# A change to a kernel

A Trainium2 kernel in raw Bass for eight cores. Each change is traced through the code before it is run; then its result is given, and at the end why.

## The inputs

From the reference program:

~~~python
D_MODEL = 1024
BATCH = 1
SEQ = 1024
DEPTH = 1
HEAD_DIM = D_MODEL // 16
ATTN_HEADS = 8
ATTN_KV_HEADS = 2
ATTN_GROUP = ATTN_HEADS // ATTN_KV_HEADS
ATTN_WIDTH = ATTN_HEADS * HEAD_DIM
KV_WIDTH = ATTN_KV_HEADS * HEAD_DIM
WINDOW = 128
BLOCK = 128
ROPE_THETA = 10000.0
POOL_WINDOWS = (2, 4, 8, 16)
POOL_GROUPS = 4
POOL_WIDTH = D_MODEL - ATTN_WIDTH
POOL_CH = POOL_WIDTH // POOL_GROUPS
MIX_WIDTH = ATTN_WIDTH + POOL_WIDTH
IN_WIDTH = ATTN_WIDTH + 2 * KV_WIDTH + POOL_WIDTH
PEER_HEADS = 8
PEER_N_KEYS = 128
PEER_N_EXPERTS = PEER_N_KEYS * PEER_N_KEYS
PEER_TOPK = 16
PEER_QDIM = 256
PEER_HALF = PEER_QDIM // 2
PEER_CHUNK = 128
DEEPNORM_ALPHA = (2.0 * DEPTH) ** 0.25
DEEPNORM_BETA = (8.0 * DEPTH) ** -0.25
LN_EPS = 1e-5
kernel_name = "hybrid_swa_sink_pool_peer_deepnorm_adaln"
_drawn_inputs = setup_inputs
def setup_inputs(seed: int = 0) -> dict:
    key = jax.random.key(seed)
    ks = jax.random.split(key, 20)
    def nrm(k, shape, s):
        return jax.random.normal(k, shape, jnp.float32) * s
    col_scale = jnp.concatenate([
        jnp.ones((ATTN_WIDTH + KV_WIDTH,), jnp.float32),
        jnp.full((KV_WIDTH + POOL_WIDTH,), DEEPNORM_BETA, jnp.float32)])
    return {
        "x": nrm(ks[0], (BATCH, SEQ, D_MODEL), 1.0),
        "c": nrm(ks[1], (BATCH, D_MODEL), 1.0),
        "w_ada": nrm(ks[2], (DEPTH, D_MODEL, 6 * D_MODEL), 0.1 * D_MODEL ** -0.5),
        "b_ada": nrm(ks[3], (DEPTH, 6 * D_MODEL), 0.02),
        "w_in": nrm(ks[4], (DEPTH, D_MODEL, IN_WIDTH), D_MODEL ** -0.5) * col_scale,
        "attn_sinks": nrm(ks[5], (DEPTH, ATTN_HEADS), 1.0),
        "w_pool": nrm(ks[6], (DEPTH, POOL_GROUPS, POOL_CH, POOL_CH), POOL_CH ** -0.5),
        "pool_scale": 1.0 + nrm(ks[7], (DEPTH, POOL_WIDTH), 0.02),
        "w_out": nrm(ks[8], (DEPTH, MIX_WIDTH, D_MODEL), DEEPNORM_BETA * MIX_WIDTH ** -0.5),
        "ln1_g": 1.0 + nrm(ks[9], (DEPTH, D_MODEL), 0.02),
        "ln1_b": nrm(ks[10], (DEPTH, D_MODEL), 0.02),
        "w_pq": nrm(ks[11], (DEPTH, D_MODEL, PEER_HEADS * PEER_QDIM), D_MODEL ** -0.5),
        "peer_k1": nrm(ks[12], (DEPTH, PEER_N_KEYS, PEER_HALF), PEER_HALF ** -0.5),
        "peer_k2": nrm(ks[13], (DEPTH, PEER_N_KEYS, PEER_HALF), PEER_HALF ** -0.5),
        "peer_u": nrm(ks[14], (DEPTH, PEER_N_EXPERTS, D_MODEL), D_MODEL ** -0.5),
        "peer_v": nrm(ks[15], (DEPTH, PEER_N_EXPERTS, D_MODEL), DEEPNORM_BETA),
        "ln2_g": 1.0 + nrm(ks[16], (DEPTH, D_MODEL), 0.02),
        "ln2_b": nrm(ks[17], (DEPTH, D_MODEL), 0.02),
    }
def setup_inputs(seed=0):
    import zlib
    import numpy as np
    out = dict(_drawn_inputs(seed))
    spreads = {}
    factors = {'attn_sinks': 8.0, 'pool_scale': 3.447, 'ln2_g': 2.86, 'ln2_b': 2.874}
    for name, (base, spread) in spreads.items():
        noise = np.random.default_rng([zlib.crc32(name.encode()), seed]).standard_normal(out[name].shape)
        drawn = base * np.exp(spread * noise) if base else spread * noise
        out[name] = __import__('jax').numpy.asarray(drawn.astype(out[name].dtype))
    for name, factor in factors.items():
        out[name] = (out[name] * factor).astype(out[name].dtype)
    return out
~~~

## The kernel

This version passes the check below. Parts that the changes do not touch are left out, as marked.

~~~python
from contextlib import ExitStack
import concourse.bass as bass
from concourse import mybir
ALU = mybir.AluOpType
ACT = mybir.ActivationFunctionType
AX = mybir.AxisListType
F32 = mybir.dt.float32
U32 = mybir.dt.uint32
CORES = 8
P = 128
D = 1024
DC = D // P
NB = 512
HD = 64
HALF = HD // 2
HEADS, KV_HEADS = 8, 2
QW, KVW = HEADS * HD, KV_HEADS * HD
ROTATED = HEADS + KV_HEADS
POOLS = (2, 4, 8, 16)
PG = len(POOLS)
PW = D - QW
QKV_W = QW + 2 * KVW
IN_W = QKV_W + PW
PEER_HEADS, KEYS, TOPK = 8, 128, 16
HALF_Q = 128
STEPS = PEER_HEADS * TOPK
FIRST = 2
ALPHA = 2.0 ** 0.25
EPS = 1e-5
NEG = -1e30
LOWEST = -3.0e38
RECTS = ((0, 2, 16), (2, 5, 5), (5, 8, 2), (8, 16, 1))
CAND = sum((a1 - a0) * w for a0, a1, w in RECTS)
SHIFT1, SCALE1, GATE1, SHIFT2, SCALE2, GATE2 = range(6)
KIND_ORDER = (SCALE1, SHIFT1, GATE1, SCALE2, SHIFT2, GATE2)
PIECE_J = 2
PIECES = DC // PIECE_J
ROWS = ("ln1_g", "ln1_b", "ln2_g", "ln2_b", GATE1, SCALE2, SHIFT2, GATE2)
ROW = {name: n for n, name in enumerate(ROWS)}
C_IDENT = 0
C_COUNT = C_IDENT + P
C_WIDTH = C_COUNT + CAND
M_MASK = 0
M_BAND = M_MASK + 2 * P
M_COS = M_BAND + PG * 2 * P
M_SIN = M_COS + 2 * HALF
M_WIDTH = M_SIN + 2 * HALF
PREV, OWN = 0, 1
OUT_PARTS = (slice(0, 5 * P), slice(5 * P, D))
SLOT = 2 * D
TILE = P // 2
PAIRED = (PEER_HEADS - 1) * TOPK
FOLD_AT = PAIRED + 6
HOT = 16
PER_SLOT = 2
HOT_SLOTS = HOT // PER_SLOT
RING = 14
UP, PICK, DOWN, MOD = "up", "pick", "down", "modulation"
UP_AFTER = (7, 7, 13, 19, 23, 29, 33, 39)
DOWN_AFTER = tuple(k | 1 for k in range(101, 101 + 2 * HOT_SLOTS, 2))
MOD_AFTER = (91, 93, 95, 97)
GATE_AT = MOD_AFTER[-1] + 3
EARLY_ROUTES = 2
ROUTE_AFTER = dict(zip(range(EARLY_ROUTES, PEER_HEADS), (4, 12, 20, 28, 36, 44)))
SHARE_AFTER = {h: k + 4 for h, k in ROUTE_AFTER.items()}
HALVES_AFTER, TURN_AT, SPREAD_FROM = 50, 53, 55
PAIRS_BY_QUERY = {6: 2, 7: 2}
PICKS_BY_QUERY = 2 * sum(PAIRS_BY_QUERY.values())
SOFT_BY_QUERY = {3: 0, 5: 1}
GELU_AT = UP_AFTER[-1] + 3
BATCH, GROUP = 4, 32
BATCHES, GROUPS, PER_GROUP = P // BATCH, P // GROUP, GROUP // BATCH
ROW_BUFS = 6
WEIGHT_LAG = 3
COLD = float(KEYS * KEYS)
def ring_order():
    order = [(UP, n) for n, k in enumerate(UP_AFTER) if k < 0]
    for k in range(STEPS):
        order.append((PICK, k))
        order += [(UP, n) for n, after in enumerate(UP_AFTER) if after == k]
        order += [(DOWN, n) for n, after in enumerate(DOWN_AFTER) if after == k]
        order += [(MOD, n) for n, after in enumerate(MOD_AFTER) if after == k]
    return order
ORDER = ring_order()
TURN = {event: n for n, event in enumerate(ORDER)}
def arrived(turn):
    return 16 * sum({PICK: 1, MOD: 0}.get(ORDER[n][0], PER_SLOT) for n in range(turn % RING, turn + 1, RING))
def on_vector(kind, n):
    return kind in (SCALE1, SHIFT1, GATE1, SCALE2) or (kind == SHIFT2 and n < PIECES - 1)
def pieces_used(kind, n):
    order = [(k, m) for k in KIND_ORDER for m in range(PIECES) if on_vector(k, m) == on_vector(kind, n)]
    return order.index((kind, n)) + 1
class Chain:
    def __init__(self, eng, sem):
        self.eng, self.sem, self.n = eng, sem, 0
    def step(self, ins):
        ins.then_inc(self.sem, 1)
        self.n += 1
    def wait(self):
        self.eng.wait_ge(self.sem, self.n)
    def link(self, ins):
        self.step(ins)
        self.wait()
def build(nc, d):
    with ExitStack() as ctx:
        sb = lambda n, s, t=F32: ctx.enter_context(nc.sbuf_tensor(n, s, t))
        sem = lambda n: ctx.enter_context(nc.semaphore(n))
        early, win = sb("early", [P, 4 * SLOT]), sb("w_in_then_mix_then_wpq", [P, 5 * SLOT])
        wout, wada = sb("w_out_then_wpq", [P, 4 * SLOT]), sb("w_ada_pieces", [P, PIECES, PIECE_J, D])
        hT = early[:, 0:2048].rearrange("p (j t) -> p j t", j=DC)
        acc_a, acc_b, acc_c, acc_d = early[:, 2048:3072], early[:, 3072:4096], early[:, 6144:7168], early[:, 7168:8192]
        ln1 = early[:, 4096:6144].rearrange("p (a n) -> p a n", a=2)
        fold = early[:, 6144:8192].rearrange("p (a n) -> p a n", a=2)
        w_qkv, w_pin = (win[:, a:b].rearrange("p (j n) -> p j n", j=DC) for a, b in ((0, DC * QKV_W), (DC * QKV_W, DC * IN_W)))
        w_out = wout[:, :].rearrange("p (j n) -> p j n", j=DC)
        in_slot = [win[:, n * SLOT:(n + 1) * SLOT] for n in range(5)]
        out_slot = [wout[:, n * SLOT:(n + 1) * SLOT] for n in range(4)]
        ada_slot = [wada[:, n, :, :].rearrange("p j n -> p (j n)") for n in range(PIECES)]
        wpq = [s.rearrange("p (j n) -> p j n", j=DC) for s in (*ada_slot[0:3], *in_slot)]
        slots = [ada_slot[3], early[:, 3 * SLOT:4 * SLOT], *out_slot[0:2], *ada_slot[0:3], in_slot[0], *out_slot[2:4], *in_slot[1:5]]
        hot_w = early[:, 0:HOT * P].rearrange("p (c t) -> p c t", c=HOT)
        uT = early[:, HOT * P:HOT * P + 2 * D].rearrange("p (b j e) -> p b j e", b=2, j=DC)
        one_col = early[:, HOT * P:HOT * P + 2 * GROUP * HOT].rearrange("p (b t c) -> p b t c", b=2, t=GROUP)
        one_row = early[:, HOT * P + D:3 * SLOT].rearrange("p (b t e) -> p b t e", b=ROW_BUFS, t=BATCH)
        at = [0]
        def mix_buffer(width):
            at[0] += width
            return win[:, at[0] - width:at[0]]
        s_all = mix_buffer(HEADS * 2 * P).rearrange("p (h k) -> p h k", h=HEADS)
# ... lines 130 to 134 left out
        pT = mix_buffer(HEADS * 2 * P).rearrange("p (n t) -> p n t", t=P)
        mixT = mix_buffer(D).rearrange("p (j t) -> p j t", j=DC)
        pooledT = mix_buffer(PW)
        v = sb("v", [P, 2, KVW])
        const, mix_const = sb("const", [P, C_WIDTH]), sb("mix_const", [P, M_WIDTH])
        ident, count = const[:, C_IDENT:C_IDENT + P], const[:, C_COUNT:C_COUNT + CAND]
        c_col, c_act, c_rep = sb("c_col", [P, DC]), sb("c_act", [P, DC]), sb("c_rep", [P, DC, P])
        b_col, mod_col = sb("b_col", [P, 2, DC]), sb("mod_col", [P, 2, DC])
        rows, pick_row, ones = sb("rows", [len(ROWS), D]), sb("pick_row", [len(ROWS), len(ROWS), P]), sb("ones", [P, P])
        ln2, gate = sb("ln2", [P, 2, D]), sb("gate", [P, D])
        x, z, h2 = sb("x", [P, D]), sb("z", [P, D]), sb("h2", [P, D])
        h2T, keysT = sb("h2T", [P, DC, P]), sb("keysT", [P, 2, KEYS])
        sink, small, w_pool, pool_col = sb("sink", [P, HEADS]), sb("small", [P, 5, HEADS]), sb("w_pool", [P, PG, P]), sb("pool_col", [P, PG])
        stats, mv, rstd, power = sb("stats", [P, 2, 2, 6]), sb("mean_var", [P, 2, 2]), sb("rstd", [P, 2, 2]), sb("power", [P, 1])
        peer_qT, score = sb("peer_qT", [P, 2, 2, P]), sb("score", [P, PEER_HEADS, 2, KEYS])
        vals, keys_u, keys_f = sb("vals", [P, 2, TOPK]), sb("keys_u", [P, 2, TOPK], U32), sb("keys_f", [P, 2, TOPK])
        rest, cand, cand_rest, cand_e = sb("rest", [P, 2, KEYS]), sb("cand", [P, CAND]), sb("cand_rest", [P, CAND]), sb("cand_e", [P, CAND])
        top, pos_u, pos_f = sb("top", [P, TOPK]), sb("pos_u", [P, TOPK], U32), sb("pos_f", [P, TOPK])
        picked = z[:, 0:TOPK * CAND].rearrange("p (k n) -> p k n", k=TOPK)
        expert_f, expert_u = sb("expert_f", [P, PEER_HEADS, TOPK]), sb("expert_u", [P, STEPS], U32)
        last_u = sb("last_u", [P, 2], U32)
        soft, soft_sum, gates = sb("soft", [P, PEER_HEADS, TOPK]), sb("soft_sum", [P, PEER_HEADS, 2]), sb("gates", [P, STEPS])
        hid, act_u, weight, diag = sb("hid", [P, STEPS]), sb("act_u", [P, STEPS]), sb("weight", [P, STEPS]), sb("diag", [P, 4, P])
        tile_diag = diag[:, :, :].rearrange("p b (c t) -> p (b c) t", c=2)
# ... lines 159 to 162 left out
        turn_keys, square, key_of_rank, before = (z[:, n * P:(n + 1) * P] for n in range(4))
# ... lines 164 to 169 left out
        ps = ctx.enter_context(nc.psum_tensor("ps", [P, 8 * NB], F32))
        bank = lambda b, n=1: ps[:, b * NB:(b + n) * NB]
# ... lines 172 to 181 left out
        row_done, row_copied = sem("row_done"), sem("row_copied")
# ... lines 183 to 186 left out
        scores_done, s_ready, negm_ready, exp_done = sem("scores_done"), sem("s_ready"), sem("negm_ready"), sem("exp_done")
        rden_ready, probs_ready, pT_done, pT_ready = sem("rden_ready"), sem("probs_ready"), sem("pT_done"), sem("pT_ready")
        y_done, mixb_ready, pv_done, mixa_ready = sem("y_done"), sem("mixb_ready"), sem("pv_done"), sem("mixa_ready")
        gate_done, gate_ready, scale2_done, shift2_done = sem("gate_done"), sem("gate_ready"), sem("scale2_done"), sem("shift2_done")
        out_done, var_ready, rstd_ready, h2_ready = sem("out_done"), sem("var_ready"), sem("rstd_ready"), sem("h2_ready")
        h2_turned, h2T_ready, x1_ready = sem("h2_turned"), sem("h2T_ready"), sem("x1_ready")
        q_done, qT_ready, key_scores_done, score_ready = sem("q_done"), sem("qT_ready"), sem("key_scores_done"), sem("score_ready")
        top_ready, soft_done, route_ready, gates_ready = sem("top_ready"), sem("soft_done"), sem("route_ready"), sem("gates_ready")
        hid_ready, gelu_done, weight_ready, diag_ready = sem("hid_ready"), sem("gelu_done"), sem("weight_ready"), sem("diag_ready")
        gate2_in = [sem(f"gate2_in{n}") for n in range(PIECES)]
        slot_free, out_ready = sem("slot_free"), sem("out_ready")
        square_ready, norms_done, rank_ready, hot_keys_done, up_ready = sem("square_ready"), sem("norms_done"), sem("rank_ready"), sem("hot_keys_done"), sem("up_ready")
        u_turned, uT_ready, hot_hid_done, hot_gelu_done = sem("u_turned"), sem("uT_ready"), sem("hot_hid_done"), sem("hot_gelu_done")
        halves_ready, by_pick_turned, row_ones_ready = sem("halves_ready"), sem("by_pick_turned"), sem("row_ones_ready")
        spread_done, hot_w_ready, down_ready = sem("spread_done"), sem("hot_w_ready"), sem("down_ready")
        tile_ready, paired_copied = sem("tile_ready"), sem("paired_copied")
        dve_chain = sem("dve_chain")
        block = ctx.enter_context(nc.Block())
        @block.sync
        def _(sp):
            def load_kind(kind, first=0, end=PIECES):
                for n in range(first, end):
                    if kind != KIND_ORDER[0]:
                        before = KIND_ORDER[KIND_ORDER.index(kind) - 1]
                        sp.wait_ge(ada_by_dve if on_vector(before, n) else ada_by_pe, pieces_used(before, n))
                    sp.dma_start(wada[:, n, :, :], d["w_ada"][kind, n]).then_inc(ada_in[n], 16)
            sp.dma_start(c_col[:, :], d["c"]).then_inc(c_in, 16)
            load_kind(SCALE1)
            sp.dma_start(keysT[:, :, :], d["keysT"]).then_inc(keys_in, 16)
            load_kind(SHIFT1)
            sp.dma_start(b_col[:, :, :], d["b_col"]).then_inc(b_in, 16)
            sp.dma_start(hT[:, :, :], d["xT"]).then_inc(xT_in, 16)
            for n in range(PIECES):
                js = slice(n * PIECE_J, (n + 1) * PIECE_J)
                sp.dma_start(w_qkv[:, js, :], d["w_qkv"][n]).then_inc(w_qkv_in[n], 16)
            sp.dma_start(w_pin[:, :, :], d["w_pin"]).then_inc(w_pin_in, 16)
            for dst, name in ((mix_const[:, :], "mix_const"), (w_pool[:, :, :], "w_pool"), (pool_col[:, :], "pool_scale")):
                sp.dma_start(dst, d[name]).then_inc(mix_in, 16)
            sp.dma_start(sink[:, :], d["attn_sinks"].to_broadcast([P, HEADS])).then_inc(mix_in, 16)
            load_kind(GATE1)
            for n in range(2):
                js = slice(n * DC // 2, (n + 1) * DC // 2)
                sp.dma_start(w_out[:, js, :], d["w_out"][n]).then_inc(w_out_in, 16)
            load_kind(SCALE2)
            load_kind(SHIFT2)
            for h in range(PEER_HEADS):
                if h < 3:
                    sp.wait_ge(ada_by_dve, pieces_used(SHIFT2, h))
                elif h == 3:
                    sp.wait_ge(out_done, 1)
                sp.dma_start(wpq[h], d["w_pq"][h]).then_inc(wpq_in[h], 16)
            for n in range(PIECES):
                turn = TURN[MOD, n]
                sp.wait_ge(slot_free, turn - RING + 1)
                sp.dma_start(slots[turn % RING].rearrange("p (j n) -> p j n", j=PIECE_J), d["w_ada"][GATE2, n]).then_inc(gate2_in[n], 16)
            for n, cols in enumerate(OUT_PARTS):
                sp.wait_ge(out_ready, n + 1)
                sp.dma_start(d["out"][:, cols], z[:, cols]).then_inc(out_stored, 16)
            sp.wait_ge(out_stored, 16 * len(OUT_PARTS))
        @block.gpsimd
        def _(pool):
            nc.gpsimd.memset(ones[:, :], 1.0).then_inc(set_up, 1)
            nc.gpsimd.memset(power[:, :], -0.5).then_inc(set_up, 1)
            for n, (init, kind) in enumerate(((acc_c, GATE1), (acc_d, SCALE2), (h2[:, :], SHIFT2))):
                nc.gpsimd.memset(init, 0.0).then_inc(init_zero, 1)
                pool.wait_ge(init_zero, n + 1)
                pool.dma_start(init[0:1, :], d["rows"][ROW[kind]:ROW[kind] + 1, :]).then_inc(init_in, 16)
            pool.wait_ge(head_in, 32)
            nc.gpsimd.tensor_copy(pick_row[:, :, :], const[0:len(ROWS), 0:len(ROWS)].unsqueeze(2).to_broadcast([len(ROWS), len(ROWS), P])).then_inc(rep_ready, 1)
            pool.wait_ge(silu_done, 1)
            nc.gpsimd.tensor_copy(c_rep[:, :, :], c_act[:, :].unsqueeze(2).to_broadcast([P, DC, P])).then_inc(rep_ready, 1)
            pool.wait_ge(set_up, 2)
            def root(n):
                pool.wait_ge(var_ready, n + 1)
                nc.gpsimd.tensor_tensor(rstd[:, n, 0:1], rstd[:, n, 1:2], power[:, :], ALU.pow).then_inc(rstd_ready, 1)
            by_half = d["uv"].rearrange("e (a n) -> (e a) n", a=2)
            def slot_of(turn):
                if turn == 0:
                    pool.wait_ge(ada_by_pe, pieces_used(SHIFT2, PIECES - 1))
                elif turn == 1:
                    pool.wait_ge(x1_ready, 1)
                elif turn in (2, 3, 8, 9):
                    pool.wait_ge(out_done, 1)
                elif turn < 8:
                    pool.wait_ge(q_done, turn - 3)
                elif turn < RING:
                    pool.wait_ge(q_done, turn - 5)
                else:
                    pool.wait_ge(slot_free, turn - RING + 1)
                return turn % RING
            def gather_hot(turn, n, index):
                slot = slot_of(turn)
                for c in range(PER_SLOT):
                    pool.indirect_dma_start(slots[slot][:, c * D:(c + 1) * D], None, by_half,
                                            bass.IndirectOffsetOnAxis(ap=index[:, n * PER_SLOT + c:n * PER_SLOT + c + 1], axis=0),
                                            bounds_check=2 * KEYS * KEYS - 1, oob_is_err=False).then_inc(uv_in[slot], 16)
            def gather_pick(turn, k):
                if k % TOPK in (0, FIRST):
                    pool.wait_ge(route_ready, 2 * (k // TOPK) + (1 if k % TOPK == 0 else 2))
                slot = slot_of(turn)
                if k == STEPS - 1:
# ... lines 288 to 291 left out
                else:
                    pool.indirect_dma_start(slots[slot], None, d["uv"], bass.IndirectOffsetOnAxis(ap=expert_u[:, k:k + 1], axis=0),
                                            bounds_check=KEYS * KEYS - 1, oob_is_err=False).then_inc(uv_in[slot], 16)
            pool.wait_ge(up_ready, 1)
            gather_hot(TURN[UP, 0], 0, up_u)
            gather_hot(TURN[UP, 1], 1, up_u)
            root(0)
            for turn, (what, n) in enumerate(ORDER):
# ... lines 300 to 305 left out
                elif what == DOWN:
                    if n == 0:
                        pool.wait_ge(down_ready, 1)
                    gather_hot(turn, n, down_u)
            root(1)
        @block.scalar
        def _(act):
            copy = lambda dst, src, scale=1.0: nc.scalar.activation(dst, src, ACT.Copy, scale=scale)
            act.dma_start(const[:, :], d["const"]).then_inc(head_in, 16)
            act.dma_start(rows[:, :], d["rows"]).then_inc(head_in, 16)
            act.wait_ge(c_in, 16)
            nc.scalar.activation(c_act[:, :], c_col[:, :], ACT.Silu).then_inc(silu_done, 1)
            def norm_row(n):
                act.wait_ge(row_done, n + 1)
                copy((ln1, ln2)[n // 2][:, n % 2, :], bank(4 + 2 * (n % 2), 2)).then_inc(row_copied, 1)
            for n in range(4):
                norm_row(n)
            act.wait_ge(x_turned, 1)
            copy(x[:, :], bank(6, 2)).then_inc(x_ready, 1)
            act.wait_ge(rope_read, 1)
            copy(v[:, OWN, :], bank(1)[:, KVW:2 * KVW])
            copy(v[:, PREV, :], bank(3)[:, KVW:2 * KVW]).then_inc(v_ready, 1)
            act.wait_ge(qk_turned, 1)
            copy(qT[:, :, :], bank(5).rearrange("p (j t) -> p j t", t=P))
            copy(kT[:, :, :], bank(3)[:, 0:2 * P].rearrange("p (b t) -> p b t", t=P)).then_inc(qkT_ready, 1)
            act.wait_ge(pool_in_done, 1)
            copy(pin[:, OWN, :], bank(2)).then_inc(pin_ready, 1)
            for r in range(2):
                act.wait_ge(negm_ready, r + 1)
# ... lines 335 to 337 left out
            for r in range(2):
# ... lines 339 to 343 left out
                if r == 0:
                    act.wait_ge(pool_in_done, 2)
                    copy(pin[:, PREV, :], bank(4)).then_inc(pin_ready, 1)
            for n in range(4):
                if n == 2:
                    act.wait_ge(pooled_done, 1)
                    copy(pooledT[:, :], bank(4)).then_inc(pooledT_ready, 1)
                act.wait_ge(pT_done, n + 1)
                copy(pT[:, 4 * n:4 * n + 4, :], bank(2 + n % 2).rearrange("p (j t) -> p j t", t=P)).then_inc(pT_ready, 1)
            act.wait_ge(pv_done, 1)
            copy(mixT[:, 0:4, :], bank(4).rearrange("p (j t) -> p j t", t=P)).then_inc(mixa_ready, 1)
            act.wait_ge(gate_done, 1)
            copy(gate[:, :], bank(6, 2)).then_inc(gate_ready, 1)
            for n in range(2):
                act.wait_ge(h2_turned, n + 1)
                copy(h2T[:, 4 * n:4 * n + 4, :], bank(4 + n).rearrange("p (j t) -> p j t", t=P)).then_inc(h2T_ready, 1)
            def copy_query(h):
                act.wait_ge(q_done, h + 1)
                if h >= 2:
                    act.wait_ge(key_scores_done, h - 1)
                copy(peer_qT[:, h % 2, :, :], bank(2 + h % 2)[:, 0:2 * P].rearrange("p (a t) -> p a t", a=2)).then_inc(qT_ready, 1)
            def copy_score(h):
                act.wait_ge(key_scores_done, h + 1)
                copy(score[:, h, :, :], bank(h % 2)[:, 0:2 * KEYS].rearrange("p (a k) -> p a k", a=2)).then_inc(score_ready, 1)
            def softmax(h):
                act.wait_ge(top_ready, h + 1)
                nc.scalar.activation(soft[:, h, :], soft[:, h, :], ACT.Exp, accum_out=soft_sum[:, h, 0:1]).then_inc(soft_done, 1)
            def weights(k):
                act.wait_ge(hid_ready, k + 1)
                nc.scalar.activation(act_u[:, k:k + 1], hid[:, k:k + 1], ACT.Gelu).then_inc(gelu_done, 1)
                act.wait_ge(gelu_done, k + 1)
                if k % TOPK == 0:
                    act.wait_ge(gates_ready, k // TOPK + 1)
                copy(weight[:, k:k + 1], act_u[:, k:k + 1], gates[:, k:k + 1]).then_inc(weight_ready, 1)
                act.wait_ge(weight_ready, k + 1)
                behind = 8 if k < PAIRED else 4
                if k >= behind:
                    act.wait_ge(slot_free, TURN[PICK, k - behind] + 1)
                if k < PAIRED:
                    copy(tile_diag[:, k % 8, :], ident_tile[:, :], weight[:, k:k + 1]).then_inc(diag_ready, 1)
                else:
                    copy(diag[:, k % 4, :], ident, weight[:, k:k + 1]).then_inc(diag_ready, 1)
            def turned_rows(c):
                act.wait_ge(u_turned, c + 1)
                if c >= 2:
                    act.wait_ge(hot_hid_done, c - 1)
                copy(uT[:, c % 2, :, :], bank(0, 2).rearrange("p (j e) -> p j e", j=DC)).then_inc(uT_ready, 1)
            def hot_gelu(g):
                act.wait_ge(hot_hid_done, 4 * g + 4)
                nc.scalar.activation(hot_w[:, 4 * g:4 * g + 4, :], bank(2 + g % 2).rearrange("p (c t) -> p c t", c=4), ACT.Gelu).then_inc(hot_gelu_done, 1)
            copy_query(0)
            copy_score(0)
            picks = 0
            for h in range(1, PEER_HEADS):
                copy_query(h)
                if h > 1:
                    copy_score(h - 1)
                if h in SOFT_BY_QUERY:
                    softmax(SOFT_BY_QUERY[h])
                for _ in range(2 * PAIRS_BY_QUERY.get(h, 0)):
                    if picks == 0:
                        act.wait_ge(tile_ready, 1)
                    weights(picks)
                    picks += 1
            copy_score(PEER_HEADS - 1)
            for h in range(len(SOFT_BY_QUERY), EARLY_ROUTES):
                softmax(h)
            act.wait_ge(x1_ready, 1)
            for what, n in ORDER:
                if what == UP:
                    for c in range(n * PER_SLOT, (n + 1) * PER_SLOT):
                        turned_rows(c)
                        if c % 4 == 0 and c > 0:
                            hot_gelu(c // 4 - 1)
                elif what == PICK:
                    if n >= PICKS_BY_QUERY:
                        weights(n)
# ... lines 421 to 425 left out
                    if n == GATE_AT:
                        act.wait_ge(gate_done, 2)
                        copy(gate[:, :], bank(0, 2)).then_inc(gate_ready, 1)
                    if n == PAIRED + 1:
                        act.wait_ge(slot_free, TURN[PICK, PAIRED - 1] + 1)
                        for half in range(2):
                            copy(paired[:, half * D:(half + 1) * D], bank(4 + 2 * half, 2)).then_inc(paired_copied, 1)
        @block.tensor
        def _(pe):
            mm = nc.tensor.matmul
            def bias_row(b, half, row, start):
                return mm(bank(b + half), pick_row[:, row, :], rows[:, half * NB:(half + 1) * NB], start=start, stop=True)
# ... lines 438 to 444 left out
            def summed_rows(b, kind, acc, pieces=PIECES):
                pe.wait_ge(ada_by_dve, pieces_used(kind, pieces - 1))
                for half in range(2):
                    last = mm(bank(b + half), ones[:, :], acc[:, half * NB:(half + 1) * NB], start=(pieces == PIECES), stop=True)
                return last
            pe.wait_ge(set_up, 2)
            pe.wait_ge(rep_ready, 2)
            def norm_row(n):
                for half in range(2):
                    last = bias_row(4 + 2 * (n % 2), half, n, True)
                last.then_inc(row_done, 1)
            for n in range(4):
                if n >= 2:
                    pe.wait_ge(row_copied, n - 1)
                norm_row(n)
            for n, (kind, acc) in enumerate(((SCALE1, acc_a), (SHIFT1, acc_b))):
                pe.wait_ge(ada_by_dve, pieces_used(kind, PIECES - 1))
                for j in range(DC):
                    last = mm(bank(3 - n)[:, j:j + 1], acc[:, j * P:(j + 1) * P], ones[:, 0:1], start=True, stop=True)
                last.then_inc(col_done, 1)
            pe.wait_ge(row_copied, 4)
            pe.wait_ge(xT_in, 16)
            for j in range(DC):
                last = nc.tensor.transpose(bank(6, 2)[:, j * P:(j + 1) * P], hT[:, j, OWN * P:(OWN + 1) * P], ident)
            last.then_inc(x_turned, 1)
            def project(j0, j1, w, *parts):
                for j in range(j0, j1):
                    for b, block_of, src, width in parts:
                        last = mm(bank(b)[:, 0:width], hT[:, j, block_of * P:(block_of + 1) * P], w[:, j, src:src + width],
                                  start=(j == 0), stop=(j == DC - 1))
                return last
# ... lines 476 to 521 left out
            def project_out(js, start):
                for j in js:
                    for half in range(2):
                        last = mm(bank(half), mixT[:, j, :], w_out[:, j, half * NB:(half + 1) * NB], start=(start and j == js[0]), stop=(not start and j == js[-1]))
                return last
# ... lines 527 to 554 left out
            def queries(h):
# ... lines 556 to 561 left out
                for a in range(2):
                    for j in range(DC):
                        last = mm(bank(2 + e)[:, a * P:(a + 1) * P], wpq[h][:, j, a * HALF_Q:(a + 1) * HALF_Q], h2T[:, j, :],
                                  start=(j == 0), stop=(j == DC - 1))
                last.then_inc(q_done, 1)
            def key_scores(h):
                e = h % 2
# ... lines 569 to 574 left out
            def add_half(k, half):
                slot = slots[TURN[PICK, k] % RING]
                return mm(bank(2 + half), diag[:, k % 4, :], slot[:, D + half * NB:D + (half + 1) * NB], start=False, stop=(k == STEPS - 1))
            def add_expert(k):
                pe.wait_ge(diag_ready, k + 1)
                add_half(k, 0)
                add_half(k, 1).then_inc(slot_free, 1)
# ... lines 582 to 592 left out
            def fold_pairs():
                pe.wait_ge(paired_copied, 2)
                for half in range(2):
                    for r in range(2):
                        mm(bank(2 + half)[r * TILE:(r + 1) * TILE, :], ident_tile[:, :], paired[:, r * D + half * NB:r * D + (half + 1) * NB], start=False, stop=False)
            def turn_rows(c):
                turn = TURN[UP, c // PER_SLOT]
                pe.wait_ge(uv_in[turn % RING], arrived(turn))
                if c == 0:
                    pe.wait_ge(score_ready, PEER_HEADS)
                else:
                    pe.wait_ge(uT_ready, c)
# ... lines 605 to 632 left out
            def add_hot(n):
                turn = TURN[DOWN, n]
                if n == 0:
                    pe.wait_ge(hot_w_ready, GROUPS)
                pe.wait_ge(uv_in[turn % RING], arrived(turn))
                for c in range(n * PER_SLOT, (n + 1) * PER_SLOT):
                    v_rows = slots[turn % RING][:, (c % PER_SLOT) * D:(c % PER_SLOT + 1) * D]
# ... lines 640 to 668 left out
            for what, n in ORDER[:-2]:
# ... lines 670 to 678 left out
                elif what == MOD:
                    add_modulation(n)
                elif PICKS_BY_QUERY <= n < PAIRED and n % 2 == 1:
                    if n == TURN_AT:
                        turn_by_pick()
                    for b in (n - 2 - SPREAD_FROM, n - 1 - SPREAD_FROM):
                        if 0 <= b < BATCHES:
                            spread(b)
                    add_pair(n - 1)
                elif n >= PAIRED:
                    add_expert(n)
                    if n == FOLD_AT:
                        fold_pairs()
            pe.wait_ge(diag_ready, STEPS - 1)
            add_half(STEPS - 2, 0)
            pe.wait_ge(diag_ready, STEPS)
            pe.wait_ge(last_v_in, 16)
            add_half(STEPS - 1, 0).then_inc(slot_free, 1)
            add_half(STEPS - 2, 1)
            add_half(STEPS - 1, 1).then_inc(slot_free, 1)
        @block.vector
        def _(dve):
            V = nc.vector
            chain = Chain(dve, dve_chain)
            dve.wait_ge(head_in, 32)
            V.tensor_tensor(ident_tile[:, :], ident[:, 0:TILE], ident[:, TILE:P], ALU.add).then_inc(tile_ready, 1)
            for lo in range(0, P, CAND):
                chain.step(V.tensor_scalar(iota_row[:, lo:min(lo + CAND, P)], count[:, 0:min(CAND, P - lo)], float(lo), None, ALU.add))
# ... lines 707 to 742 left out
            for j in range(DC):
                V.tensor_scalar(hT[:, j, :], hT[:, j, :], mod_col[:, 0, j:j + 1], mod_col[:, 1, j:j + 1], ALU.mult, ALU.add).then_inc(hT_ready, 1)
            dve.wait_ge(mix_in, 64)
            dve.wait_ge(proj_done, 1)
# ... lines 747 to 761 left out
            def scores_and_max(r):
                hs = slice(4 * r, 4 * r + 4)
                dve.wait_ge(scores_done, r + 1)
                V.scalar_tensor_tensor(s_all[:, hs, :], bank(2 * r, 2).rearrange("p (n k) -> p n k", n=4), HD ** -0.5,
                                       mix_const[:, M_MASK:M_MASK + 2 * P].unsqueeze(1).to_broadcast([P, 4, 2 * P]), ALU.mult, ALU.add).then_inc(s_ready, 1)
                dve.wait_ge(s_ready, r + 1)
                chain.link(V.tensor_reduce(small[:, 0, hs], s_all[:, hs, :], AX.X, ALU.max))
# ... lines 769 to 771 left out
            def denominators(r):
                hs = slice(4 * r, 4 * r + 4)
                dve.wait_ge(exp_done, r + 1)
                chain.link(V.tensor_tensor(small[:, 0, hs], small[:, 2, hs], small[:, 3, hs], ALU.add))
                V.reciprocal(small[:, 4, hs], small[:, 0, hs]).then_inc(rden_ready, 1)
# ... lines 777 to 801 left out
            chain.link(V.tensor_scalar(up_u[:, :], bank(2)[:, KEYS:KEYS + HOT], 2.0, key_rank[:, 3:4], ALU.mult, ALU.add))
            V.tensor_scalar(hot_row[:, :], hot_row[:, :], 1.0, None, ALU.add).then_inc(up_ready, 1)
            def norm_root(n):
                chain.wait()
                chain.link(V.bn_aggr(mv[:, n, :], stats[:, n, :, :]))
                V.tensor_scalar_add(rstd[:, n, 1:2], mv[:, n, 1:2], EPS).then_inc(var_ready, 1)
            def centred(dst, n, gain):
                return V.scalar_tensor_tensor(dst, z[:, :], mv[:, n, 0:1], gain, ALU.subtract, ALU.mult)
            dve.wait_ge(gate_ready, 1)
# ... lines 811 to 816 left out
            norm_root(0)
            dve.wait_ge(row_copied, 2)
            dve.wait_ge(scale2_done, 1)
            for n in range(2):
# ... lines 821 to 825 left out
            dve.wait_ge(rstd_ready, 1)
            V.scalar_tensor_tensor(h2[:, :], h2[:, :], rstd[:, 0, 0:1], fold[:, 1, :], ALU.mult, ALU.add).then_inc(h2_ready, 1)
            chain.link(centred(x[:, :], 0, ln1[:, 0, :]))
            V.scalar_tensor_tensor(x[:, :], x[:, :], rstd[:, 0, 0:1], ln1[:, 1, :], ALU.mult, ALU.add).then_inc(x1_ready, 1)
            def route_keys(h):
                dve.wait_ge(score_ready, h + 1)
                for a in range(2):
                    last = V.max(vals[:, a, 0:8], score[:, h, a, :])
                chain.link(last)
                for a in range(2):
                    V.max_index(keys_u[:, a, 0:8], vals[:, a, 0:8], score[:, h, a, :])
                    last = V.match_replace(rest[:, a, :], vals[:, a, 0:8], score[:, h, a, :], LOWEST)
                chain.link(last)
                for a in range(2):
                    last = V.max(vals[:, a, 8:16], rest[:, a, :])
                chain.link(last)
                for a in range(2):
                    last = V.max_index(keys_u[:, a, 8:16], vals[:, a, 8:16], rest[:, a, :])
                chain.step(last)
                lo = 0
                for a0, a1, w in RECTS:
                    hi, shape = lo + (a1 - a0) * w, [P, a1 - a0, w]
                    last = V.tensor_tensor(cand[:, lo:hi].rearrange("p (a b) -> p a b", b=w), vals[:, 0, a0:a1].unsqueeze(2).to_broadcast(shape),
                                           vals[:, 1, 0:w].unsqueeze(1).to_broadcast(shape), ALU.add)
                    lo = hi
                chain.link(last)
                chain.step(V.tensor_copy(keys_f[:, :, :], keys_u[:, :, :]))
            def route_picks(h):
                chain.wait()
                chain.link(V.max(top[:, 0:8], cand[:, :]))
                V.max_index(pos_u[:, 0:8], top[:, 0:8], cand[:, :])
                chain.link(V.match_replace(cand_rest[:, :], top[:, 0:8], cand[:, :], LOWEST))
                chain.link(V.max(top[:, 8:16], cand_rest[:, :]))
                chain.step(V.max_index(pos_u[:, 8:16], top[:, 8:16], cand_rest[:, :]))
                V.tensor_scalar(soft[:, h, :], top[:, :], top[:, 0:1], None, ALU.subtract).then_inc(top_ready, 1)
                shape = [P, TOPK, HOT]
                chain.link(V.tensor_tensor(is_hot, keys_f[:, 1, :].unsqueeze(2).to_broadcast(shape), hot_key[:, :].unsqueeze(1).to_broadcast(shape), ALU.is_equal))
                chain.link(V.tensor_reduce(hot_flag[:, :], is_hot, AX.X, ALU.max))
                chain.link(V.scalar_tensor_tensor(keys_f[:, 1, :], hot_flag[:, :], COLD, keys_f[:, 1, :], ALU.mult, ALU.add))
                lo = 0
                for a0, a1, w in RECTS:
                    hi, shape = lo + (a1 - a0) * w, [P, a1 - a0, w]
                    V.scalar_tensor_tensor(cand_e[:, lo:hi].rearrange("p (a b) -> p a b", b=w), keys_f[:, 0, a0:a1].unsqueeze(2).to_broadcast(shape),
                                           float(KEYS), keys_f[:, 1, 0:w].unsqueeze(1).to_broadcast(shape), ALU.mult, ALU.add)
                    lo = hi
                chain.wait()
                chain.link(V.tensor_copy(pos_f[:, :], pos_u[:, :]))
                for k in range(TOPK):
                    last = V.scalar_tensor_tensor(picked[:, k, :], count, pos_f[:, k:k + 1], cand_e[:, :], ALU.is_equal, ALU.mult,
                                                  accum_out=expert_f[:, h, k:k + 1])
                    if k == FIRST - 1:
                        chain.link(last)
                        V.tensor_copy(expert_u[:, h * TOPK:h * TOPK + FIRST], expert_f[:, h, 0:FIRST]).then_inc(route_ready, 1)
                chain.link(last)
                if h == PEER_HEADS - 1:
                    for part in range(2):
                        V.tensor_scalar(last_u[:, part:part + 1], expert_f[:, h, TOPK - 1:TOPK], 2.0, float(part), ALU.mult, ALU.add)
                V.tensor_copy(expert_u[:, h * TOPK + FIRST:(h + 1) * TOPK], expert_f[:, h, FIRST:]).then_inc(route_ready, 1)
            def share(h):
                dve.wait_ge(soft_done, h + 1)
                ks = slice(h * TOPK, (h + 1) * TOPK)
                chain.link(V.reciprocal(soft_sum[:, h, 1:2], soft_sum[:, h, 0:1]))
                chain.link(V.tensor_scalar(shares[:, ks], soft[:, h, :], soft_sum[:, h, 1:2], None, ALU.mult))
                V.scalar_tensor_tensor(gates[:, ks], expert_f[:, h, :], COLD, shares[:, ks], ALU.is_lt, ALU.mult).then_inc(gates_ready, 1)
            def hidden(k):
                turn = TURN[PICK, k]
                dve.wait_ge(uv_in[turn % RING], arrived(turn))
                u = slots[turn % RING][:, 0:D]
                V.scalar_tensor_tensor(u, u, 1.0, h2[:, :], ALU.mult, ALU.mult, accum_out=hid[:, k:k + 1]).then_inc(hid_ready, 1)
            def halves():
                V.tensor_scalar(half_u[:, 0, :], expert_u[:, :], 7, KEYS - 1, ALU.logical_shift_right, ALU.bitwise_and)
                chain.link(V.tensor_scalar(half_u[:, 1, :], expert_u[:, :], KEYS - 1, None, ALU.bitwise_and))
                V.tensor_copy(half_f[:, :, :], half_u[:, :, :]).then_inc(halves_ready, 1)
            def take_by_pick():
                dve.wait_ge(by_pick_turned, 1)
                dve.wait_ge(hot_hid_done, HOT)
                chain.link(V.tensor_copy(by_pick[:, :, :], bank(0)[:, 0:3 * P].rearrange("p (a t) -> p a t", a=3)))
# ... lines 903 to 921 left out
            def rows_to_load():
                dve.wait_ge(hot_w_ready, GROUPS)
                chain.link(V.tensor_reduce(hot_used[:, :], hot_w[:, :, :], AX.X, ALU.max, apply_absolute_value=True))
                chain.link(V.tensor_scalar(hot_used[:, :], hot_used[:, :], 0.0, 2 * COLD, ALU.is_equal, ALU.mult))
                V.tensor_tensor(down_u[:, :], hot_used[:, :], hot_row[:, :], ALU.add).then_inc(down_ready, 1)
            def route(h):
                route_keys(h)
                route_picks(h)
            route(0)
            route(1)
            share(0)
            for h in range(2, EARLY_ROUTES):
                route(h)
                share(h - 1)
            dve.wait_ge(h2_ready, 1)
            for k in range(STEPS):
                hidden(k)
                if k == 1:
                    share(EARLY_ROUTES - 1)
                for h in range(EARLY_ROUTES, PEER_HEADS):
                    if k == ROUTE_AFTER[h]:
                        route_keys(h)
                    if k == ROUTE_AFTER[h] + 1:
                        route_picks(h)
                    if k == SHARE_AFTER[h]:
                        share(h)
                if k == HALVES_AFTER:
                    halves()
                b = k - SPREAD_FROM
                if b == 0:
                    take_by_pick()
                if 0 <= b < BATCHES:
                    if b % PER_GROUP == 0:
                        col_ones(b // PER_GROUP)
                    row_ones(b)
                if (b - WEIGHT_LAG) % PER_GROUP == 0 and 0 < (b - WEIGHT_LAG) // PER_GROUP <= GROUPS:
                    hot_weight((b - WEIGHT_LAG) // PER_GROUP - 1)
                if b == BATCHES + WEIGHT_LAG:
                    rows_to_load()
            dve.wait_ge(gate_ready, 2)
            dve.wait_ge(x1_ready, 1)
            dve.wait_ge(row_copied, 4)
            for half in range(2):
                cols = slice(half * NB, (half + 1) * NB)
                dve.wait_ge(slot_free, len(ORDER) - 1 + half)
                chain.link(V.scalar_tensor_tensor(z[:, cols], gate[:, cols], 1.0, bank(2 + half), ALU.add, ALU.mult))
                chain.link(V.scalar_tensor_tensor(z[:, cols], x[:, cols], ALPHA, z[:, cols], ALU.mult, ALU.add))
                chain.step(V.bn_stats(stats[:, 1, half, :], z[:, cols]))
            norm_root(1)
            chain.link(centred(z[:, :], 1, ln2[:, 0, :]))
            dve.wait_ge(rstd_ready, 2)
            for cols in OUT_PARTS:
                V.scalar_tensor_tensor(z[:, cols], z[:, cols], rstd[:, 1, 0:1], ln2[:, 1, cols], ALU.mult, ALU.add).then_inc(out_ready, 1)
def shape_constants(core):
    import numpy as np
    const, mix = np.zeros((P, C_WIDTH), np.float32), np.zeros((P, M_WIDTH), np.float32)
    const[:, C_IDENT:C_IDENT + P] = np.eye(P)
    const[:, C_COUNT:C_COUNT + CAND] = np.arange(CAND)
    q, s = np.arange(P)[:, None], np.arange(2 * P)[None, :]
    rel = q + P - s
    band = (rel >= 0) & (rel < P) & ((s >= P) | (core > 0))
    mix[:, M_MASK:M_MASK + 2 * P] = np.where(band, 0.0, NEG)
    s, t = np.arange(P)[:, None], np.arange(P)[None, :]
    for g, w in enumerate(POOLS):
        tokens = np.minimum(t + 1, w) if core == 0 else w
        own = np.where((s <= t) & (t - s < w), 1.0 / tokens, 0.0) - (s == t)
        prev = np.where((t + P - s < w) & (core > 0), 1.0 / w, 0.0)
        for b, table in ((OWN, own), (PREV, prev)):
            at = M_BAND + (2 * g + b) * P
            mix[:, at:at + P] = table
    freqs = np.float32(10000.0) ** (-np.arange(HALF, dtype=np.float32) / np.float32(HALF))
    for b in (OWN, PREV):
        pos = np.maximum((core - 1 + b) * P + np.arange(P), 0).astype(np.float32)
        ang = pos[:, None] * freqs[None, :]
        mix[:, M_COS + b * HALF:M_COS + (b + 1) * HALF] = np.cos(ang)
        mix[:, M_SIN + b * HALF:M_SIN + (b + 1) * HALF] = np.sin(ang)
    return const, mix
def kernel(x, c, w_ada, b_ada, w_in, attn_sinks, w_pool, pool_scale, w_out, ln1_g, ln1_b,
# ... lines 1000 to 1003 left out
    def by_chunk(w):
        return np.ascontiguousarray(w.reshape(DC, P, -1).transpose(1, 0, 2))
    def by_piece(w, pieces):
        return np.ascontiguousarray(w.reshape(pieces, DC // pieces, P, -1).transpose(0, 2, 1, 3))
# ... lines 1008 to 1030 left out
    d = {n: nc.dram_tensor(f"in_{n}_dram", a.shape, mybir.dt.from_np(a.dtype), kind="ExternalInput").ap() for n, a in maps[0].items()}
    d["out"] = nc.dram_tensor("out_dram", (P, D), F32, kind="ExternalOutput").ap()
# ... lines 1033 to 1036 left out
~~~

## The check

Each version is built for the chip and then run in the instruction-level simulator with its race detector on. The run must end, and the outputs must be finite and agree with the reference within bounds. A version can fail by a data race, a semaphore race, a deadlock, NaN or inf, wrong values, a read of memory that it has not written, or a refusal by the build. The simulator fills memory that was never written with NaN and refuses most reads of bytes that still belong to an earlier tile.

## Change 1, to the kernel above

~~~diff
--- before.py
+++ after.py
@@ -54,19 +54,20 @@
 HOT = 16
 PER_SLOT = 2
 HOT_SLOTS = HOT // PER_SLOT
-RING = 14
+RING = 15
+NORM_AT = FOLD_AT + 2
 UP, PICK, DOWN, MOD = "up", "pick", "down", "modulation"
 UP_AFTER = (7, 7, 13, 19, 23, 29, 33, 39)
-DOWN_AFTER = tuple(k | 1 for k in range(101, 101 + 2 * HOT_SLOTS, 2))
-MOD_AFTER = (91, 93, 95, 97)
+DOWN_AFTER = tuple(k | 1 for k in range(107, 107 + 2 * HOT_SLOTS, 2))
+MOD_AFTER = (95, 97, 99, 101)
 GATE_AT = MOD_AFTER[-1] + 3
-EARLY_ROUTES = 2
-ROUTE_AFTER = dict(zip(range(EARLY_ROUTES, PEER_HEADS), (4, 12, 20, 28, 36, 44)))
+EARLY_ROUTES, SECOND_ROUTE = 2, 3
+ROUTE_AFTER = dict(zip(range(EARLY_ROUTES, PEER_HEADS), (8, 16, 24, 32, 40, 48)))
 SHARE_AFTER = {h: k + 4 for h, k in ROUTE_AFTER.items()}
-HALVES_AFTER, TURN_AT, SPREAD_FROM = 50, 53, 55
-PAIRS_BY_QUERY = {6: 2, 7: 2}
+HALVES_AFTER, TURN_AT, SPREAD_FROM = 54, 57, 59
+PAIRS_BY_QUERY = {5: 1, 6: 2, 7: 2}
 PICKS_BY_QUERY = 2 * sum(PAIRS_BY_QUERY.values())
-SOFT_BY_QUERY = {3: 0, 5: 1}
+SOFT_BY_QUERY = {3: 0}
 GELU_AT = UP_AFTER[-1] + 3
 BATCH, GROUP = 4, 32
 BATCHES, GROUPS, PER_GROUP = P // BATCH, P // GROUP, GROUP // BATCH
@@ -105,6 +106,7 @@
     with ExitStack() as ctx:
         sb = lambda n, s, t=F32: ctx.enter_context(nc.sbuf_tensor(n, s, t))
         sem = lambda n: ctx.enter_context(nc.semaphore(n))
+        spare = sb("spare", [P, SLOT])
         early, win = sb("early", [P, 4 * SLOT]), sb("w_in_then_mix_then_wpq", [P, 5 * SLOT])
         wout, wada = sb("w_out_then_wpq", [P, 4 * SLOT]), sb("w_ada_pieces", [P, PIECES, PIECE_J, D])
         hT = early[:, 0:2048].rearrange("p (j t) -> p j t", j=DC)
@@ -117,7 +119,7 @@
         out_slot = [wout[:, n * SLOT:(n + 1) * SLOT] for n in range(4)]
         ada_slot = [wada[:, n, :, :].rearrange("p j n -> p (j n)") for n in range(PIECES)]
         wpq = [s.rearrange("p (j n) -> p j n", j=DC) for s in (*ada_slot[0:3], *in_slot)]
-        slots = [ada_slot[3], early[:, 3 * SLOT:4 * SLOT], *out_slot[0:2], *ada_slot[0:3], in_slot[0], *out_slot[2:4], *in_slot[1:5]]
+        slots = [ada_slot[3], early[:, 3 * SLOT:4 * SLOT], *out_slot[0:2], *ada_slot[0:3], in_slot[0], *out_slot[2:4], *in_slot[1:5], spare[:, :]]
         hot_w = early[:, 0:HOT * P].rearrange("p (c t) -> p c t", c=HOT)
         uT = early[:, HOT * P:HOT * P + 2 * D].rearrange("p (b j e) -> p b j e", b=2, j=DC)
         one_col = early[:, HOT * P:HOT * P + 2 * GROUP * HOT].rearrange("p (b t c) -> p b t c", b=2, t=GROUP)
@@ -141,7 +143,7 @@
         c_col, c_act, c_rep = sb("c_col", [P, DC]), sb("c_act", [P, DC]), sb("c_rep", [P, DC, P])
         b_col, mod_col = sb("b_col", [P, 2, DC]), sb("mod_col", [P, 2, DC])
         rows, pick_row, ones = sb("rows", [len(ROWS), D]), sb("pick_row", [len(ROWS), len(ROWS), P]), sb("ones", [P, P])
-        ln2, gate = sb("ln2", [P, 2, D]), sb("gate", [P, D])
+        gate = sb("gate", [P, D])
         x, z, h2 = sb("x", [P, D]), sb("z", [P, D]), sb("h2", [P, D])
         h2T, keysT = sb("h2T", [P, DC, P]), sb("keysT", [P, 2, KEYS])
         sink, small, w_pool, pool_col = sb("sink", [P, HEADS]), sb("small", [P, 5, HEADS]), sb("w_pool", [P, PG, P]), sb("pool_col", [P, PG])
@@ -269,9 +271,9 @@
                     pool.wait_ge(out_done, 1)
                 elif turn < 8:
                     pool.wait_ge(q_done, turn - 3)
-                elif turn < RING:
+                elif turn < RING - 1:
                     pool.wait_ge(q_done, turn - 5)
-                else:
+                elif turn >= RING:
                     pool.wait_ge(slot_free, turn - RING + 1)
                 return turn % RING
             def gather_hot(turn, n, index):
@@ -317,8 +319,8 @@
             nc.scalar.activation(c_act[:, :], c_col[:, :], ACT.Silu).then_inc(silu_done, 1)
             def norm_row(n):
                 act.wait_ge(row_done, n + 1)
-                copy((ln1, ln2)[n // 2][:, n % 2, :], bank(4 + 2 * (n % 2), 2)).then_inc(row_copied, 1)
-            for n in range(4):
+                copy(ln1[:, n, :], bank(4 + 2 * n, 2)).then_inc(row_copied, 1)
+            for n in range(2):
                 norm_row(n)
             act.wait_ge(x_turned, 1)
             copy(x[:, :], bank(6, 2)).then_inc(x_ready, 1)
@@ -404,10 +406,10 @@
                     if picks == 0:
                         act.wait_ge(tile_ready, 1)
                     weights(picks)
+                    if picks == SECOND_ROUTE:
+                        softmax(1)
                     picks += 1
             copy_score(PEER_HEADS - 1)
-            for h in range(len(SOFT_BY_QUERY), EARLY_ROUTES):
-                softmax(h)
             act.wait_ge(x1_ready, 1)
             for what, n in ORDER:
                 if what == UP:
@@ -453,16 +455,14 @@
                 for half in range(2):
                     last = bias_row(4 + 2 * (n % 2), half, n, True)
                 last.then_inc(row_done, 1)
-            for n in range(4):
-                if n >= 2:
-                    pe.wait_ge(row_copied, n - 1)
+            for n in range(2):
                 norm_row(n)
             for n, (kind, acc) in enumerate(((SCALE1, acc_a), (SHIFT1, acc_b))):
                 pe.wait_ge(ada_by_dve, pieces_used(kind, PIECES - 1))
                 for j in range(DC):
                     last = mm(bank(3 - n)[:, j:j + 1], acc[:, j * P:(j + 1) * P], ones[:, 0:1], start=True, stop=True)
                 last.then_inc(col_done, 1)
-            pe.wait_ge(row_copied, 4)
+            pe.wait_ge(row_copied, 2)
             pe.wait_ge(xT_in, 16)
             for j in range(DC):
                 last = nc.tensor.transpose(bank(6, 2)[:, j * P:(j + 1) * P], hT[:, j, OWN * P:(OWN + 1) * P], ident)
@@ -689,6 +689,9 @@
                     add_expert(n)
                     if n == FOLD_AT:
                         fold_pairs()
+                    if n == NORM_AT:
+                        norm_row(2)
+                        norm_row(3)
             pe.wait_ge(diag_ready, STEPS - 1)
             add_half(STEPS - 2, 0)
             pe.wait_ge(diag_ready, STEPS)
@@ -928,16 +931,15 @@
                 route_keys(h)
                 route_picks(h)
             route(0)
-            route(1)
+            route_keys(1)
             share(0)
-            for h in range(2, EARLY_ROUTES):
-                route(h)
-                share(h - 1)
             dve.wait_ge(h2_ready, 1)
             for k in range(STEPS):
                 hidden(k)
-                if k == 1:
-                    share(EARLY_ROUTES - 1)
+                if k == SECOND_ROUTE:
+                    route_picks(1)
+                if k == SECOND_ROUTE + 2:
+                    share(1)
                 for h in range(EARLY_ROUTES, PEER_HEADS):
                     if k == ROUTE_AFTER[h]:
                         route_keys(h)
@@ -960,7 +962,7 @@
                     rows_to_load()
             dve.wait_ge(gate_ready, 2)
             dve.wait_ge(x1_ready, 1)
-            dve.wait_ge(row_copied, 4)
+            dve.wait_ge(row_done, 4)
             for half in range(2):
                 cols = slice(half * NB, (half + 1) * NB)
                 dve.wait_ge(slot_free, len(ORDER) - 1 + half)
@@ -968,10 +970,10 @@
                 chain.link(V.scalar_tensor_tensor(z[:, cols], x[:, cols], ALPHA, z[:, cols], ALU.mult, ALU.add))
                 chain.step(V.bn_stats(stats[:, 1, half, :], z[:, cols]))
             norm_root(1)
-            chain.link(centred(z[:, :], 1, ln2[:, 0, :]))
+            chain.link(centred(z[:, :], 1, bank(4, 2)))
             dve.wait_ge(rstd_ready, 2)
             for cols in OUT_PARTS:
-                V.scalar_tensor_tensor(z[:, cols], z[:, cols], rstd[:, 1, 0:1], ln2[:, 1, cols], ALU.mult, ALU.add).then_inc(out_ready, 1)
+                V.scalar_tensor_tensor(z[:, cols], z[:, cols], rstd[:, 1, 0:1], bank(6, 2)[:, cols], ALU.mult, ALU.add).then_inc(out_ready, 1)
 def shape_constants(core):
     import numpy as np
     const, mix = np.zeros((P, C_WIDTH), np.float32), np.zeros((P, M_WIDTH), np.float32)
~~~

### Trace

1. The diff in order.
   - Constants: `RING` 14→15; new `NORM_AT` = 118+2 = 120; `DOWN_AFTER` starts at 107; `MOD_AFTER` 95..101; routes 2..7 at 8..48; `HALVES_AFTER, TURN_AT, SPREAD_FROM` = 54, 57, 59; `PAIRS_BY_QUERY` gains `5: 1`; `SOFT_BY_QUERY` loses head 1. `UP_AFTER` is untouched.
   - Buffers: `spare` [P, 2048] added as slot 14; `ln2` [P, 2, 1024] removed.
   - Pool: `slot_of` gives turn 14 no wait.
   - Scalar: `norm_row` only for 0, 1; `softmax(1)` after `weights(3)`.
   - Tensor: norm rows 2, 3 move to pick 120, in banks 4 to 7; the `row_copied` wait becomes 2.
   - Vector: route 1 is split, with `route_picks(1)` at k = 3 and `share(1)` at k = 5; the tail waits on `row_done` 4 and reads banks 4 to 7.

2. Space. `spare` takes 8192 bytes per partition and `ln2` gives 8192 back. Growth is zero.

3. Turn numbers. Picks 0..7 are turns 0..7. `UP_AFTER` has 7 twice, so UP 0 and UP 1 are turns 8 and 9. Picks 8..13 are turns 10..15, UP 2 is 16, picks 14..19 are 17..22, UP 3 (after pick 19) is 23, pick 20 is 24. The total is 128+8+8+4 = 148, matching `slot_free, len(ORDER) - 1 + half` = 147 and 148: as many increments as events.

4. Does turn 14 need a wait? Slot 14 is `spare[:, :]`, a fresh tensor with no earlier user. Turn 29 is its next and waits `slot_free` 15. Turns 10..13 still wait `q_done` 5..8, covering `in_slot[1:5]`, which hold `wpq[4]` to `wpq[7]`. Closed for turn 14.

5. Split route 1. Can the engines block each other? Vector runs `route(0)`, `route_keys(1)` (needs `score_ready` 2, from `copy_score(1)` at h = 2), then `share(0)`, needing `softmax(0)` at h = 3. Scalar reaches h = 3 after the score copy. `softmax(1)` follows `weights(3)`, needing `hid_ready` 4; `route_picks(1)` follows `hidden(3)` and raises `top_ready` to 2. `share(1)` at k = 5 needs `soft_done` 2. Picks 0..5 need at most `q_done` 2 (turn 5 waits turn-3). Pick 16 needs `route_ready` 3, given at k = 3. No cycle appears on the printed lines.

6. Shared scratch. `cand` and `keys_f` live from `route_keys(1)` to `route_picks(1)`. Between them run `share(0)` and `hidden(0..3)`, which touch neither. `route_keys(2)` is at k = 8. `picked` lies in `z`, whose earlier readers `centred(x[:, :], 0, ...)` come earlier in the same vector program and are linked. Closed.

7. Late schedule. `route_picks(7)` is at 49, `halves` at 54, spreading covers k = 59..90 on vector and n = 61..91 on tensor, `rows_to_load` is at 59+35 = 94, MOD at 95..101, gate copy at 104, DOWN at 107..121. Each consumer remains after its producer. The inner waits of `spread`, `hot_weight` and `add_modulation` are left out.

8. Norm rows in PSUM. Banks 4 to 7 are copied to `paired` at scalar pick 113, and `fold_pairs` at 118 has `pe.wait_ge(paired_copied, 2)`. `norm_row(2)` and `norm_row(3)` come at 120 on the same queue, then raise `row_done` to 3 and 4; vector waits 4. The tail operations each have one PSUM input, with `z` in SBUF, which the Trainium skill allows on VectorE. The printed later matmuls write banks 2 and 3; the banks of `add_hot`, whose last two calls follow 117..121, are left out. Nothing printed faults this.

9. Early pairs. `PICKS_BY_QUERY` is now 2*(1+2+2) = 10. Scalar handles picks 0, 1 at h = 5, picks 2..5 at h = 6, picks 6..9 at h = 7, and its ORDER loop handles only `n >= PICKS_BY_QUERY`. The tensor ORDER loop has `PICKS_BY_QUERY <= n < PAIRED and n % 2 == 1`, so its first pair there is (10, 11). Picks 8 and 9 must therefore be added before that loop or not at all. Their turns 10 and 11 need `q_done` 5 and 6, met by then, so no deadlock.

10. Does the count in `slot_free` still name the right slots? Waits assume frees happen in turn order: `pool.wait_ge(slot_free, turn - RING + 1)`. Before the change the early picks were 0..7, turns 0..7, exactly the turns before UP 0. Now turns 10 and 11 are freed in the query phase, while turns 8 and 9 are freed by the UP work in the later ORDER loop. `turn_rows(0)` cannot be earlier: it has `pe.wait_ge(score_ready, PEER_HEADS)`, and scalar's `turned_rows` also comes only after all query-phase work.

11. Running it. After pairs 0 to 8, `slot_free` is 10, with turns 0..7, 10, 11 free. Turn 23 (UP 3) goes to slot 23 % 15 = 8 and waits `slot_free` ≥ 23-14 = 9. That is met by the pair of picks 8 and 9. Slot 8 still holds the rows of UP 0 that `turn_rows(0)` and `turn_rows(1)` must read. Turn 24 (pick 20) goes to slot 9 and waits ≥ 10, also met while UP 1 is unread.

12. Does another line order the gather behind the read? On the pool queue, turns 15..22 wait `slot_free` 1..8, all met by the early picks. Pick 16 and pick 18 wait `route_ready` 3 and 4, given after `hidden(3)`. `gather_hot(turn, n, up_u)` for UP 3 shows only `slot_of`. None of these waits depends on `turn_rows(0)`. `uv_in[8]` goes from 32 to 64 by the new DMAs, and tensor waits `arrived(8)` = 32, which does not hold the writer back.

13. Consequence. The DMA into `slots[8]` and TensorE's reads of it are unordered; likewise slot 9. If the DMA lands first, the hot keys get wrong rows; if it lands later, the accesses are still unordered. From turn 25 on (≥ 11, after UP 0) the count is conservative or right.

14. Weighing. Space, slot 14, the split route and the PSUM norm rows stand on the printed lines. The free-order break follows from `PICKS_BY_QUERY` = 10 against `UP_AFTER[0]` = 7 and is independent of the left-out bodies, beyond one free per event. Wrong values depend on timing; the missing order does not. The forecast is a data race on slots 8 and 9 between the ring's gathers and the transposes of the UP rows.

Verdict before the run: it fails with a data race (chance of passing: 8 in 100).

### Result

The version produced NaN or inf.

~~~text
NonfiniteError: spare has 28672 nan elements, 21.875%
~~~

## Trying a fix

The message gives 28672 NaN as 21.875% of a read of `spare`: 131072 elements, 128 × 1024, so `slots[...][:, 0:D]` in `hidden`, with 28 whole rows NaN. `route_picks` adds `COLD` to a hot key, which lifts its expert index past `bounds_check=KEYS * KEYS - 1`; with `oob_is_err=False` that row is skipped. Fourteen slots held finite weights before their first gather. Slot 14, added by `slots = [..., spare[:, :]]`, held nothing; its first user, turn 14, is pick 12. A later zero gate cannot remove NaN. A repair can write `spare` once, ordered before turn 14; a Pool memset does this and keeps the skipping. Separately, steps 9 to 13 hold: turns 23 and 24 need frees 11 and 12, since picks 8 and 9 free first.

~~~diff
--- before.py
+++ after.py
@@ -197,5 +197,5 @@
         hid_ready, gelu_done, weight_ready, diag_ready = sem("hid_ready"), sem("gelu_done"), sem("weight_ready"), sem("diag_ready")
         gate2_in = [sem(f"gate2_in{n}") for n in range(PIECES)]
-        slot_free, out_ready = sem("slot_free"), sem("out_ready")
+        slot_free, out_ready, spare_ready = sem("slot_free"), sem("out_ready"), sem("spare_ready")
         square_ready, norms_done, rank_ready, hot_keys_done, up_ready = sem("square_ready"), sem("norms_done"), sem("rank_ready"), sem("hot_keys_done"), sem("up_ready")
         u_turned, uT_ready, hot_hid_done, hot_gelu_done = sem("u_turned"), sem("uT_ready"), sem("hot_hid_done"), sem("hot_gelu_done")
@@ -259,4 +259,5 @@
             nc.gpsimd.tensor_copy(c_rep[:, :, :], c_act[:, :].unsqueeze(2).to_broadcast([P, DC, P])).then_inc(rep_ready, 1)
             pool.wait_ge(set_up, 2)
+            nc.gpsimd.memset(spare[:, :], 0.0).then_inc(spare_ready, 1)
             def root(n):
                 pool.wait_ge(var_ready, n + 1)
@@ -274,6 +275,11 @@
                 elif turn < RING - 1:
                     pool.wait_ge(q_done, turn - 5)
-                elif turn >= RING:
-                    pool.wait_ge(slot_free, turn - RING + 1)
+                elif turn < RING:
+                    pool.wait_ge(spare_ready, 1)
+                else:
+                    freed = turn - RING + 1
+                    if turn - RING in (TURN[UP, 0], TURN[UP, 1]):
+                        freed += PICKS_BY_QUERY - TURN[UP, 0]
+                    pool.wait_ge(slot_free, freed)
                 return turn % RING
             def gather_hot(turn, n, index):
~~~

Zeros under the skipped rows make `hid` finite, and `spare_ready` orders the memset before the first gather into slot 14. Turns 23 and 24 now wait for 11 and 12, the frees of UP 0 and UP 1 after ten early picks; neither needs pick 19 or later, so no cycle arises. One semaphore is added and no space. The remaining risk is a fault in left-out bodies: the banks of `add_hot` after the norm rows, or another wait tied to the old schedule. Chance of passing: 80 in 100.

The patched version passed the check.

The run confirms that the patched version passes, though not on a chip. The patch cures the NaN by clearing `spare` before its first gather. The `freed` hunk was not run alone, so it is not proven; it assumes one free per early pick in left-out calls, and delays the two gathers until UP 0 and UP 1 are freed. "Fourteen slots held finite weights" is false for `early[:, 3 * SLOT:4 * SLOT]`, which held `fold`.

## Why change 1 failed

A gather that skips out-of-range rows leaves the slot's old bytes, and those bytes are still read, so they have to be finite; this comes from the code and the message. Before the change every slot already held finite weights, accumulators or folded rows.

The trace's second fault has its own rule: a count of frees names a slot only if that slot's own free is always among those counted, so where frees of later turns come early and no other wait orders the gather behind the read, the wait on the count for a slot they overtake has to be raised past them or another wait added.

On a chip the leftover bytes would be read. Finite ones would be multiplied by a zero gate; NaN or inf ones would spoil the sum.

The trace in hindsight. Step 4 went wrong: "`spare[:, :]`, a fresh tensor with no earlier user" was taken as safety, so only an earlier reader was sought. It assumed that every gather fills all 128 partitions. The printed `COLD` line in `route_picks`, `bounds_check` and `oob_is_err=False` show otherwise. Step 3's own count puts pick 12 at turn 14, so the first read could have been named.

Steps 10 to 13 named a second fault, and the recount holds, given one free per early pick in the query phase, a call that is left out. No report shows this race, so the runs do not confirm it; the patched version waits past it. Step 14 repeated the error of step 4 when it said that slot 14 stands on the printed lines, and so it ranked the race first. Step 8 has a small slip: the last two `add_hot` calls follow picks 119 and 121, so only one comes after the norm rows at 120.

To carry over. When a new buffer joins a ring filled by gathers that may skip out-of-range rows, and its readers take the skipped rows too, check that something finite is written to it before its first gather; a zero weight later does not cancel a NaN.
